# A change to a kernel

A Trainium2 kernel in raw Bass. Each change is traced through the code before it is run; then its result is given, and at the end why.

## The inputs

From the reference program:

~~~python
D_MODEL = 1024
BATCH = 1
SEQ = 128
DEPTH = 2
DEC_BATCH = 1
DEC_SEQ = 256
PAST_LEN = 128
GRID_W = 64
N_EVEN = (DEPTH + 1) // 2
N_ODD = DEPTH // 2
NORM_EPS = 1e-6
ROPE_BASE = 10000.0
HA = 4
DKA = 128
DVA = 128
GLA_CHUNK = 16
HB = 4
DKB = 128
DVB = 128
MLSTM_CHUNK = 64
HQ_C = 8
HKV_C = 2
G_C = HQ_C // HKV_C
HD_C = 64
WINDOW = 128
BAND_BLOCK = 128
H_D = 8
D_CQ = 384
D_C = 256
NOPE = 64
ROPE = 32
VD = 64
Q_BLOCK = 128
D_FF = -(-8 * D_MODEL // (3 * 256)) * 256
MIX_EVEN = HA * DVA + HB * DVB
MIX_ODD = HQ_C * HD_C + H_D * VD
EVEN_SPLITS = (HA * DKA, HA * DKA, HA * DKA, HA * DVA, HA * DVA, HB * DKB, HB * DKB, HB * DVB, HB * DVB, 4 * HB)
ODD_SPLITS = (HQ_C * HD_C, HKV_C * HD_C, HKV_C * HD_C, D_CQ, D_C, ROPE)
P_EVEN = sum(EVEN_SPLITS)
P_ODD = sum(ODD_SPLITS)
F32 = jnp.float32
kernel_name = 'hybrid_diffusion_prefix_trunk_step'
~~~

The reference program's inputs, by name, type and shape:

~~~text
x_prompt: float32 [1, 128, 1024]
x_sample: float32 [1, 256, 1024]
state_hgrn: float32 [1, 1, 2, 4, 128, 128]
state_mlstm_c: float32 [1, 1, 2, 4, 128, 128]
state_mlstm_n: float32 [1, 1, 2, 4, 128]
state_mlstm_m: float32 [1, 1, 2, 4]
cache_swa_k: float32 [1, 1, 128, 2, 64]
cache_swa_v: float32 [1, 1, 128, 2, 64]
cache_mla_ckv: float32 [1, 1, 128, 256]
cache_mla_krope: float32 [1, 1, 128, 32]
c: float32 [1, 1024]
c_ctx: float32 [1024]
w_in_even: float32 [1, 1024, 4624]
hgrn_lower_bounds: float32 [2, 2, 512]
hgrn_norm_g: float32 [1, 128]
mlstm_gate_bias: float32 [1, 4, 4]
mlstm_norm_g: float32 [1, 128]
w_out_even: float32 [1, 1024, 1024]
w_in_odd: float32 [1, 1024, 1440]
swa_sink: float32 [1, 8]
mla_q_norm_g: float32 [1, 384]
mla_w_uq: float32 [1, 384, 768]
mla_kv_norm_g: float32 [1, 256]
mla_w_uk: float32 [1, 256, 512]
mla_w_uv: float32 [1, 256, 512]
w_out_odd: float32 [1, 1024, 1024]
ada_w: float32 [2, 1024, 6144]
ada_b: float32 [2, 6144]
norm1_g: float32 [2, 1024]
norm2_g: float32 [2, 1024]
ffn_w1: float32 [2, 1024, 2816]
ffn_w3: float32 [2, 1024, 2816]
ffn_w2: float32 [2, 2816, 1024]
final_norm_g: float32 [1024]
~~~

## The kernel

This version passes the check below. Parts that the changes do not touch are left out, as marked.

~~~python
from contextlib import ExitStack
import numpy as np
import concourse.bass as bass
from concourse import mybir
F32 = mybir.dt.float32
F32R = mybir.dt.float32r
I32 = mybir.dt.int32
ALU = mybir.AluOpType
ACT = mybir.ActivationFunctionType
AX = mybir.AxisListType
P = 128
D = 1024
DT = D // P
TC = 128
TL = 256
T = TC + TL
NCH = T // P
H = 4
FF = 2816
FT = FF // P
WE = 4624
WO = 1440
EPS = 1e-6
HS = 8
TK = T + P
BIG = 1e30
TURN_LAG, VALUE_LAG = 2, 3
PR = 3
LEVELS = [0, 1, 2, 4, 8, 16, 32, 64]
TURN_HEADS = {2: (0, 1), 3: (2, 3, 4), 5: (5,), 7: (6,)}
ROWS = {}
# ... lines 32 to 37 left out
NROWS = _n
CONSTS = {}
# ... lines 40 to 44 left out
NCONST = _n
# ... lines 46 to 49 left out
NALL = _n
def shape_constants():
    out = np.zeros((P, NALL), np.float32)
    def put(name, value):
        a, k = CONSTS[name]
        out[:value.shape[0], a:a + k] = value.reshape(value.shape[0], k)
    put("ident", np.eye(P, dtype=np.float32))
    put("ones", np.ones((P, P), np.float32))
    put("strips", np.tile(np.eye(32, 2, dtype=np.float32), (4, 1)))
    pos = np.arange(TL)
    rows, cols = (pos // 64).astype(np.float32), (pos % 64).astype(np.float32)
    for name, d, n in (("swa", 64, 2), ("mla", 32, 4)):
        ax, half = d // 2, d // 4
# ... lines 63 to 74 left out
        put(name + "_cos", np.tile(cos, (n, 1)))
        put(name + "_sin", np.tile(sin, (n, 1)))
        put(name + "_turn", np.kron(np.eye(n, dtype=np.float32), turn))
    s, t = np.arange(P)[:, None], np.arange(P)[None, :]
    lv = [(s == t)] + [(s // (2 * L) == t // (2 * L)) & (s // L != t // L) for L in LEVELS[1:]]
# ... lines 80 to 87 left out
    rep[96:] = np.tile(np.eye(32, dtype=np.float32), (1, 4))
    put("rep", rep)
    return out
ADA_PLACES = {"start": 4, "norm0": 1, "hgrn_norm": 1, "mlstm": 4, "mlstm_norm": 1, "norm1": 1, "ffn0": 10,
              "norm2": 1, "norm3": 1}
assert sum(ADA_PLACES.values()) == 24
VADA, VADA_UP = 2 * ADA_PLACES["ffn0"], 12
VADA_AT_UP = {3 + 3 * n // 2: n for n in range(VADA_UP)}
VADA_AT_DOWN = {n: VADA_UP + n for n in range(VADA - VADA_UP)}
def ada_pairs(place):
    at = 0
    for name, n in ADA_PLACES.items():
        if name == place:
            return range(at, at + n)
        at += n
    raise KeyError(place)
# ... lines 104 to 106 left out
    def ada(place, pairs=None):
        units.extend((f"ada{p // 12}", 2 * (p % 12) + i, DT, 256)
                     for p in (ada_pairs(place) if pairs is None else pairs) for i in range(2))
# ... lines 110 to 141 left out
def build(nc, I, O):
    units = plan_units()
    RAW, SPLIT = 3, 2
# ... lines 145 to 150 left out
    with ctx:
        def sb(name, shape, dt=F32):
            return ctx.enter_context(nc.sbuf_tensor(name, shape, dt))
        def sem(name):
            return ctx.enter_context(nc.semaphore(name))
        X = sb("X", [P, DT, T])
# ... lines 157 to 180 left out
        def overlay(tensors):
            with ExitStack() as phase:
                return [phase.enter_context(nc.sbuf_tensor(n, s, dt)) for n, s, dt in tensors]
        xtok, vec_rows, ada_rows = overlay([
            ("xtok", [P, NCH, D], F32), ("vec_rows", [P, P], F32), ("ada_rows", [96, P], F32)])
        HB = [P, H, T]
        (q, PFSI, kf, kb, SF, PX, Qd, Kd, Am, S0, C0, va, vb, ga, E67, qm, km, tot, cols) = overlay(
            [("q", HB, F32), ("PFSI", [P, 2, H, T], F32)] + [(n, HB, F32) for n in ("kf", "kb", "SF", "PX", "Qd", "Kd")]
            + [("Am", [P, NCH, H, P], F32), ("S0", [P, 2, H, P], F32), ("C0", [P, 2, H, P + 1], F32),
               ("va", [P, NCH, 512], F32), ("vb", [P, NCH, H, P + 1], F32), ("ga", [P, NCH, 512], F32),
               ("E67", [P, 2, 512], F32), ("qm", HB, F32), ("km", HB, F32), ("tot", [P, 2, H], F32),
               ("cols", [P, 40], F32)])
        PF, SI = PFSI[:, 0], PFSI[:, 1]
# ... lines 194 to 210 left out
        def cst(name):
            a, k = CONSTS[name]
            return const[:, a:a + k] if a < NCONST else const_odd[:, a - NCONST:a - NCONST + k]
# ... lines 214 to 233 left out
        Aw = flat(Qd)[:, 0:1024].rearrange("p (b n) -> p b n", b=2)
        C_new = Am[:].rearrange("p c h t -> p (c h t)")[:, 0:8 * (P + 1)].rearrange("p (j v) -> p j v", j=8)
        G = gates[:, 0:48].rearrange("p (c j) -> p c j", c=NCH)
        LF = gates[:, 64:88].rearrange("p (c d h) -> p c d h", c=NCH, d=2)
        LE = gates[:, 96:120].rearrange("p (c d h) -> p c d h", c=NCH, d=2)
        GB = gates[:, 128:176].rearrange("p (c k h) -> p c k h", c=NCH, k=4)
# ... lines 240 to 244 left out
        m_rows = nc.dram_tensor("m_rows", (H, 2, 512), F32).ap()
        two_banks = [ctx.enter_context(nc.psum_tensor(f"banks{i}", [P, 1024], F32)) for i in range(4)]
        bank = [two_banks[i // 2][:, i % 2 * 512:i % 2 * 512 + 512] for i in range(8)]
        class Ring:
            def __init__(self, name, banks, places=bank):
                self.name, self.banks, self.n, self.at, self.places = name, banks, len(banks), {}, places
                self.done = sem(name + "_filled")
                self.free = [sem(f"{name}{b}_read") for b in banks]
            def fill(self, pe, key):
                m = self.at[key] = len(self.at)
                if m >= self.n:
                    pe.wait_ge(self.free[m % self.n], m // self.n)
                return self.places[self.banks[m % self.n]]
            def filled(self, eng, key):
                eng.wait_ge(self.done, self.at[key] + 1)
                return self.places[self.banks[self.at[key] % self.n]]
            def read(self, key):
                return self.free[self.at[key] % self.n]
            def was_read(self, eng, key):
                eng.wait_ge(self.read(key), self.at[key] // self.n + 1)
        dense = Ring("dense", [0, 1, 2])
        adas = Ring("ada", [3, 4])
        misc = Ring("misc", [5, 6, 7])
# ... lines 268 to 272 left out
        S = {}
        def signal(*names):
            for n in names:
                S[n] = sem(n)
# ... lines 277 to 304 left out
        def mix_part(h, tile):
            kind, part, j = tile
            base = 0 if kind == "swa" else 4
            return h[:, base + 2 * j:base + 2 * j + 2, 0:P] if part == "ctx" else h[:, base + j, P:T]
        def mix_bank(bk, tile):
            return bk[:, 0:2 * P].rearrange("p (j t) -> p j t", j=2) if tile[1] == "ctx" else bk[:, 0:2 * P]
        marks = {}
        def mark(mm, key):
            marks[key] = len(marks) + 1
            mm.then_inc(S["half_used"], 1)
# ... lines 315 to 321 left out
        def sides(ap, w):
            return ap.rearrange("p (x n) -> p x n", x=2)[:, :, 0:w]
        def sinks(ap, pairs):
            return ap.rearrange("p (x j) -> p x j", x=2)[:, :, pairs[0]:pairs[-1] + 1]
# ... lines 326 to 328 left out
        def _(pe):
            def raw_unit(u):
                pe.wait_ge(raw_in[u % RAW], raw_need[u])
                return raw[u % RAW][:, 0:2048].rearrange("p (k n) -> p k n", k=DT)
            def weight(u, kt, k, c, n=P):
                at = units[u][3] * k + c
                return w_hi[split_index[u] % SPLIT][:, at:at + n], w_lo[split_index[u] % SPLIT][:, at:at + n]
            def three(out, terms, first=True, last=True):
                for j, (s_hi, s_lo, m_hi, m_lo) in enumerate(terms):
                    pe.matmul(out, s_hi, m_hi, start=first and j == 0, stop=False)
                    pe.matmul(out, s_hi, m_lo, start=False, stop=False)
                    mm = pe.matmul(out, s_lo, m_hi, start=False, stop=last and j == len(terms) - 1)
                return mm
            def unit_ready(u):
                pe.wait_ge(S["lo_ready"], split_index[u] + 1)
            def features(key, u, c, k_tiles=DT, x=(h_hi, h_lo), n=T):
                out = dense.fill(pe, key)[:, 0:n]
                unit_ready(u)
                three(out, [(*weight(u, k_tiles, k, c), x[0][:, k, 0:n], x[1][:, k, 0:n]) for k in range(k_tiles)])\
                    .then_inc(dense.done, 1)
                release[u] = (dense.done, dense.at[key] + 1)
            def first_features(keys, u, ready):
                outs = [dense.fill(pe, key)[:, 0:T] for key in keys]
                unit_ready(u)
                for k in range(DT):
                    pe.wait_ge(S["h_ready"], ready + k + 1)
                    for i, out in enumerate(outs):
                        mm = three(out, [(*weight(u, DT, k, i * P), h_hi[:, k, :], h_lo[:, k, :])], k == 0, k == DT - 1)
                        if k == DT - 1:
                            mm.then_inc(dense.done, 1)
                release[u] = (dense.done, dense.at[keys[1]] + 1)
            def tokens(key, u, c, n, chunk, k_tiles=DT, x=(h_hi, h_lo), out=None, more=False, last=True):
                bk = dense.fill(pe, key) if out is None else out[0]
                at = 0 if out is None else out[1]
                unit_ready(u)
                terms = []
                for k in range(k_tiles):
                    w1, w2 = weight(u, k_tiles, k, c, n)
                    s = slice(chunk * P, chunk * P + P)
                    terms.append((x[0][:, k, s], x[1][:, k, s], w1, w2))
                for j, (s_hi, s_lo, m_hi, m_lo) in enumerate(terms):
# ... lines 370 to 376 left out
            def turn(ring, key, parts):
                bk = ring.fill(pe, key)
                for at, src in parts:
                    rows, cols = src.shape
                    tr = pe.transpose(bk[0:cols, at:at + rows], src, const[0:rows, 0:rows])
                tr.then_inc(ring.done, 1)
            def vada_half(n):
                p = first_vada + n // 2
                if n % 2 == 0:
                    vada_out[0] = adas.fill(pe, ("ada", p))
                pe.wait_ge(vada_in[n % 2], 16 * (n // 2 + 1))
                mm = strips(vada_out[0], n % 2, vada_raw[:, n % 2, :].rearrange("p (k n) -> p k n", k=DT))
                if n % 2:
                    mm.then_inc(adas.done, 1)
                else:
                    mm.then_inc(S["vada_half"], 1)
            vada_out = [None]
            def strips(out, i, w):
                for k in range(DT):
                    g = k % 4
                    mm = pe.matmul(out[32 * g:32 * g + 32, 256 * i:256 * i + 256], cond[:, k, :], w[:, k, :],
                                   start=i == 0 and k < 4, stop=k >= 4, skip_group_check=True)
                return mm
            columns_made = [0]
            def columns_to(end):
                while columns_made[0] < end:
                    p = columns_made[0]
                    out = adas.fill(pe, ("mod", p))
                    adas.was_read(pe, ("ada", p))
                    for j in range(4):
                        mm = pe.matmul(out[:, 2 * j:2 * j + 2], ada_row[:, p % 2, j * P:j * P + P], cst("strips"),
                                       start=j == 0, stop=True, skip_group_check=True)
                    mm.then_inc(adas.done, 1)
                    columns_made[0] += 1
# ... lines 411 to 425 left out
            def stat(n):
                out = misc.fill(pe, ("stat", n))
                for i in range(2):
                    pe.wait_ge(S["sq_ready"], 2 * n + i + 1)
                    mm = pe.matmul(out[:, 0:T], ones, sq[:, i, :], start=i == 0, stop=i == 1)
                mm.then_inc(misc.done, 1)
            def turn_y(m):
                dense.was_read(pe, ("down", 1, m))
                turn(misc, ("y", m), [(c * P, X[:, m, c * P:(c + 1) * P]) for c in range(NCH)])
            def out_projection(l, ready):
                first_features([("out", l, m) for m in range(2)], number[(f"out{l}", 0)], ready)
                for m in range(2, DT):
                    features(("out", l, m), number[(f"out{l}", m // 2)], m % 2 * P)
            def ffn(l, ready):
# ... lines 440 to 450 left out
                for m in range(DT):
                    out = dense.fill(pe, ("down", l, m))[:, 0:T]
                    for half in range(2):
                        u = number[(f"down{l}", 2 * m + half)]
                        unit_ready(u)
                        for k in range(11):
                            f = 11 * half + k
                            if m == 0:
                                pe.wait_ge(S["u_ready"], FT * l + f + 1)
                            mm = three(out, [(*weight(u, 11, k, 0), u_hi[:, f, :], u_lo[:, f, :])],
                                       f == 0, f == FT - 1)
                        if half == 0:
                            mark(mm, ("half", l, m))
                            release[u] = (S["half_used"], marks[("half", l, m)])
                    mm.then_inc(dense.done, 1)
                    release[u] = (dense.done, dense.at[("down", l, m)] + 1)
# ... lines 467 to 474 left out
            pe.wait_ge(S["const_in"], 16)
            pe.wait_ge(S["c_in"], 32)
            turn(misc, "cond", [(0, vec_rows[0:2 * DT, :])])
            misc.was_read(pe, "cond")
            modulation("start", range(0, 1))
            pe.wait_ge(S["x_in"], 32)
            for c in range(NCH):
                for g in range(2):
                    turn(dense, ("x", c, g), [(j * P, xtok[:, c, (4 * g + j) * P:(4 * g + j + 1) * P])
                                              for j in range(4)])
            pe.wait_ge(S["rows_in"], 16 * (len(ROWS) - 2))
            turn(misc, "vec", [(0, vec_rows[0:NROWS, :])])
            pe.wait_ge(S["adab_in"], 16)
            turn(misc, "ada_b", [(0, ada_rows[:, :])])
            pe.wait_ge(S["small_in"], 48)
            out = misc.fill(pe, "rowb")
            pe.matmul(out[:, 0:32], ones[0:1, :], row_in[:, :], start=True, stop=True).then_inc(misc.done, 1)
            modulation("start", range(1, 3))
            stat(0)
            modulation("start", range(3, 4))
            columns_to(4)
            in0 = lambda c: (number[("in0", c // 256)], c % 256)
            first_features([("in0", 0), ("in0", 1)], number[("in0", 0)], 0)
            for j in range(2, 12):
                features(("in0", j), *in0(j * P))
            def level(i):
                pe.wait_ge(S["level_ready"], i + 1)
                for c in range(NCH):
                    out = misc.fill(pe, ("level", i, c))
                    k_side, q_side = (km, q) if i == 0 else (Kd, Qd)
                    for h in range(H):
                        mm = pe.matmul(out[:, h * P:(h + 1) * P], k_side[:, h, c * P:(c + 1) * P],
                                       q_side[:, h, c * P:(c + 1) * P], start=h == 0, stop=h == H - 1,
                                       skip_group_check=True)
                    mm.then_inc(misc.done, 1)
            def gate_step(j):
                if j == 6:
                    u = number[("gates", 0)]
                    out = dense.fill(pe, "gate_rows")
                    unit_ready(u)
                    mm = three(out[0:16, 0:T], [(*weight(u, DT, k, 0, 16), h_hi[:, k, :], h_lo[:, k, :])
                                                for k in range(DT)])
                    mm.then_inc(dense.done, 1)
                    release[u] = (dense.done, dense.at["gate_rows"] + 1)
                elif j == 7:
                    dense.was_read(pe, "gate_rows")
                    turn(dense, "gates", [(16 * c, gate_rows[:, c * P:(c + 1) * P]) for c in range(NCH)])
                elif j == 9:
                    tri_f, tri_b = cst("tri_f"), cst("tri_b")
                    pe.wait_ge(S["gates_log"], 1)
                    out = dense.fill(pe, "B")
                    for d, tri, order in ((0, tri_f, (0, 1, 2)), (1, tri_b, (0, 2, 1))):
                        for i, c in enumerate(order):
                            o = out[:, (c * 2 + d) * 4:(c * 2 + d) * 4 + 4]
                            if i == 2:
                                pe.matmul(o, ones, LF[:, order[1], d, :], start=False, stop=False,
                                          skip_group_check=True)
                            mm = pe.matmul(o, tri, LF[:, c, d, :], start=d == 0 and c == 0, stop=True,
                                           skip_group_check=True)
                    mm.then_inc(dense.done, 1)
                elif 10 <= j < 13:
                    c = j - 10
                    dense.was_read(pe, "B")
                    turn(dense, ("rows", c), [(k * P, GB[:, c, k, :]) for k in range(4)])
                elif j == 16:
                    pe.wait_ge(S["rows_m"], 2)
                    turn(dense, "m_cols", [((c * 2 + d) * 4, row_M[:, d, c * P:(c + 1) * P])
                                           for c in range(NCH) for d in range(2)])
            def hgrn_end(j):
# ... lines 544 to 547 left out
                elif j == 15:
                    for i, c in enumerate((0, 0, 1, 2)):
                        misc.was_read(pe, ("kfin", i))
                        out = misc.fill(pe, ("kv", i))
                        for h in range(H):
                            mm = pe.matmul(out[:, h * P:(h + 1) * P], kt4[i][:, h * P:(h + 1) * P],
                                           va[:, c, h * P:(h + 1) * P], start=h == 0, stop=h == H - 1,
                                           skip_group_check=True)
                        mm.then_inc(misc.done, 1)
                    turn(misc, "k_tok", [(h * P, km[:, h, 0:P]) for h in range(H)])
                elif j == 17:
                    for c in range(NCH):
                        misc.was_read(pe, ("level", len(LEVELS) - 1, c))
                    for c in range(NCH):
                        if c == 1:
# ... lines 563 to 566 left out
                        for h in range(H):
                            o = out[:, h * P:(h + 1) * P]
                            t = slice(c * P, (c + 1) * P)
                            terms = [(Am[:, c, h, :], va[:, c, h * P:(h + 1) * P])]
                            if c:
                                terms.append((Qd[:, h, t], (S0 if c == 1 else S1)[:, 0, h, :]))
                                terms.append((Kd[:, h, t], (S1 if c == 1 else S0)[:, 1, h, :]))
                            for a, (s, m) in enumerate(terms):
                                mm = pe.matmul(o, s, m, start=h == 0 and a == 0,
                                               stop=h == H - 1 and a == len(terms) - 1, skip_group_check=True)
                        mm.then_inc(misc.done, 1)
            def modulation_half(p, i):
                u = number[(f"ada{p // 12}", 2 * (p % 12) + i)]
                if i == 0:
                    half_out[0] = adas.fill(pe, ("ada", p))
                mm = strips(half_out[0], i, raw_unit(u))
                if i == 0:
                    mark(mm, ("ada", p))
                    release[u] = (S["half_used"], marks[("ada", p)])
                else:
                    mm.then_inc(adas.done, 1)
                    release[u] = (adas.done, adas.at[("ada", p)] + 1)
            half_out = [None]
            for j in range(6, 18):
# ... lines 591 to 598 left out
                if j == 6:
                    level(0)
                    level(1)
                elif j < 13:
                    level(j - 5)
                gate_step(j)
                hgrn_end(j)
            def qk(h):
                bk = qks.fill(pe, h)
                for i, (s, t) in enumerate(((1, 2), (0, 0), (1, 1), (2, 2), (2, 1))):
                    mm = pe.matmul(bk[:, i * P:(i + 1) * P], km[:, h, s * P:(s + 1) * P], qm[:, h, t * P:(t + 1) * P],
                                   start=i in (0, 4), stop=i in (3, 4), skip_group_check=True)
                mm.then_inc(qks.done, 1)
            def states(j):
                bk = mix.fill(pe, ("X", j))
                if j < 2 * H:
                    h, d = j // 2, j % 2
                    for c in (1, 2):
                        mm = pe.matmul(bk[:, (c - 1) * (P + 1):c * (P + 1)], qm[:, h, c * P:(c + 1) * P], C0[:, d, h, :],
                                       start=c == 1, stop=c == 2, skip_group_check=True)
                if j:
                    pe.wait_ge(S["k_in_ready"], j)
                    mm = pe.matmul(bk[:, 2 * (P + 1):3 * (P + 1)], k_in[:, (j - 1) % 2, :], vb[:, 0, (j - 1) // 2, :],
                                   start=j == 2 * H, stop=True, skip_group_check=True)
                mm.then_inc(mix.done, 1)
            def inner(j):
                h, d = j // 2, j % 2
                bk = mix.fill(pe, ("num", j))
                pe.wait_ge(S["A_ready"], j + 1)
                blocks = ((1, 2), (0, 0), (1, 1), (2, 2)) if d == 0 else ((0, 0), (1, 1), (2, 2), (2, 1))
                for i, (s, t) in enumerate(blocks):
                    mm = pe.matmul(bk[:, t * (P + 1):(t + 1) * (P + 1)], Aw[:, j % 2, i * P:(i + 1) * P], vb[:, s, h, :],
                                   start=i == 0, stop=i == 3, skip_group_check=True)
                mm.then_inc(mix.done, 1)
            def turn_head(i):
                pe.wait_ge(S["ht_ready"], 8 + i + 1)
                src = o_hg if i < H else hm
                turn(mix, ("head", i), [(c * P, src[:, c, i % H, :]) for c in range(NCH)])
# ... lines 637 to 677 left out
            def rotate(key, matrix, src):
                out = misc.fill(pe, key)
                pe.matmul(out[:, 0:TL], matrix, src, start=True, stop=True).then_inc(misc.done, 1)
            for j in range(3):
                features(("cq", j), in1(3 + j // 2), j % 2 * P)
# ... lines 683 to 685 left out
            def norm_of(key, k_tiles, n0):
                out = misc.fill(pe, key)
                for k in range(k_tiles):
                    pe.wait_ge(S["cq_sq"], n0 + k + 1)
                    mm = pe.matmul(out[:, 0:T], ones, sq[:, k % 2, :], start=k == 0, stop=k == k_tiles - 1)
                    if k < k_tiles - 1:
                        mark(mm, (key, k))
                mm.then_inc(misc.done, 1)
# ... lines 694 to 701 left out
            out = misc.fill(pe, ("rep",))
            pe.matmul(out[:, 0:T], cst("rep")[96:128, :], krr[96:128, :], start=True, stop=True).then_inc(misc.done, 1)
            misc.was_read(pe, ("rep",))
            rotate(("rot", 5), turn_m, kr4[:, P:T])
# ... lines 706 to 731 left out
            def scores(n, job):
# ... lines 733 to 740 left out
                both = score.fill(pe, ("s", n))
                tq = slice(t * P, (t + 1) * P)
                if kind == "swa":
                    for i, j in enumerate(pairs):
                        for x in range(2):
                            mm = pe.matmul(both[:, 512 * x + i * nk:512 * x + i * nk + nk],
                                           qc[64 * x:64 * x + 64, j, tq], kT[64 * x:64 * x + 64, k0:k0 + nk],
                                           start=i == 0, stop=t == 0, skip_group_check=True)
                    if t:
                        for x in range(2):
                            at = 512 * x + (P if t == 1 else 0)
                            mm = pe.matmul(both[:, at:at + P], ident_r[:, :], band_r[:, t - 1, :],
                                           start=False, stop=True, skip_group_check=True)
                else:
                    for i, j in enumerate(pairs):
                        for x in range(2):
                            pe.matmul(both[:, 512 * x + i * nk:512 * x + i * nk + nk],
                                      qn[64 * x:64 * x + 64, j, tq], kn[64 * x:64 * x + 64, j, k0:k0 + nk],
                                      start=i == 0, stop=False, skip_group_check=True)
                    for i, j in enumerate(pairs):
                        if i:
# ... lines 762 to 764 left out
                        for x in range(2):
                            h = 2 * j + x
                            r = h % 4 * 32
                            mm = pe.matmul(both[:, 512 * x + i * nk:512 * x + i * nk + nk],
                                           qr[r:r + 32, h // 4, tq], kr4[r:r + 32, k0:k0 + nk],
                                           start=False, stop=True, skip_group_check=True, tile_position=(r, 0))
                mm.then_inc(score.done, 1)
            def turned(n, job):
                kind, part, pairs, t, k0, nk = job
                pe.wait_ge(S["p_ready"], n + 1)
                both = turned_in.fill(pe, ("pT", n))
                w = len(pairs) * nk
                for x in range(2):
                    for i in range(w // P):
                        at = 384 * x + i * P
                        tr = pe.transpose(both[:, 512 * x + i * P:512 * x + i * P + P], pr[:, n % PR, at:at + P], ident)
                tr.then_inc(turned_in.done, 1)
            def values(n, job):
# ... lines 783 to 787 left out
                for i, j in enumerate(pairs):
                    at = i * P if part == "ctx" else (t - 1) * P
                    for k in range(nk // P):
                        chunk = k0 // P + k
                        for x in range(2):
                            v = (vt[:, chunk, 64 * x:64 * x + 64] if kind == "swa"
                                 else vm[:, chunk, (2 * j + x) * 64:(2 * j + x) * 64 + 64])
                            mm = pe.matmul(pv_bank[0][64 * x:64 * x + 64, at:at + P], v,
                                           pT[:, n % 2, 384 * x + i * nk + k * P:384 * x + i * nk + (k + 1) * P],
                                           start=k == 0 and at == 0, stop=k == nk // P - 1, skip_group_check=True)
                if last:
                    mm.then_inc(pvs.done, 1)
# ... lines 800 to 818 left out
            for c in range(NCH):
                for i in range(2):
                    mm = pe.matmul(out[:, c:c + 1], sq[:, i, c * P:(c + 1) * P], ones[:, 0:1],
                                   start=c == 0 and i == 0, stop=i == 1, skip_group_check=True)
            mm.then_inc(misc.done, 1)
        @block.sync
        def _(sp):
# ... lines 826 to 831 left out
            for u, (name, i, kt, cols) in enumerate(units):
# ... lines 833 to 847 left out
                elif name[:4] == "down":
                    rows = slice(i % 2 * 11 * P, (i % 2 + 1) * 11 * P)
                    pieces_of = [(dst, k_first(I["ffn_w2"][int(name[4])][rows, i // 2 * P:(i // 2 + 1) * P]))]
                elif name == "gates":
# ... lines 852 to 856 left out
                elif name == "out1":
                    cols = slice(i * 256, i * 256 + 256)
                    swa = w["out1"][0:512, cols].rearrange("(x j e) n -> e x j n", x=2, j=4)
                    pieces_of = [(dst[64 * x:64 * x + 64, 0:4, :], swa[:, x]) for x in range(2)]
# ... lines 861 to 876 left out
        def _(pool):
            def mask_weights(first, end):
                for j in range(first, end):
                    d = j % 2
                    pool.wait_ge(S["weights_in"], 32)
                    e = weight_in[j][:, P:512] if d == 0 else weight_in[j][:, 0:T]
                    e = e.rearrange("p (i t) -> p i t", i=3)
                    big = cst("big_f" if d == 0 else "big_b").unsqueeze(1).to_broadcast([P, 3, P])
                    pool.tensor_tensor(e, e, big, ALU.add).then_inc(S["weights_masked"], 1)
            masked_after = {split_index[number[("in0", 17)]]: (0, 2 * H)}
# ... lines 887 to 900 left out
            def step(ins):
                own[0] += 1
                ins.then_inc(S["act_own"], 1)
                act.wait_ge(S["act_own"], own[0])
            def split_to(end):
                while split_at[0] < min(end, len(split_units)):
                    s = split_at[0]
                    u = split_units[s]
                    n = units[u][2] * units[u][3]
                    act.wait_ge(raw_in[u % RAW], raw_need[u])
                    if s >= SPLIT:
                        act.wait_ge(*release[split_units[s - SPLIT]])
                    act.activation(w_hi[s % SPLIT][:, 0:n], raw[u % RAW][:, 0:n], ACT.Copy)\
                        .then_inc(S["hi_ready"], 1)
                    split_at[0] += 1
            def ahead(name, i, last=None):
                s = split_index[number[(name, i)]]
                split_to(min(s + SPLIT, last if last is not None else s + SPLIT))
            def end_of(name, n):
                return split_index[number[(name, n - 1)]] + 1
            def evacuate(ring, key, dst, src, func=ACT.Copy, **kw):
                bk = ring.filled(act, key)
                act.activation(dst, src(bk), func, **kw).then_inc(ring.read(key), 1)
            def square(src, i):
                act.activation(sq[:, i % 2, :], src, ACT.Square).then_inc(S["cq_sq"], 1)
# ... lines 926 to 940 left out
            def out_projection(l, n):
                for m in range(DT):
                    ahead(f"out{l}", m // 2, end_of(f"up{l}", FT))
                split_to(split_index[number[(f"up{l}", 0)]] + SPLIT)
            def fetch_vada(step_key):
                if step_key in fetch_at:
                    n = fetch_at[step_key]
                    p = first_vada + n // 2
                    if n >= 2 and n % 2:
                        adas.filled(act, ("ada", p - 1))
                    elif n >= 2:
                        act.wait_ge(S["vada_half"], n // 2)
                    at = 256 * (2 * (p % 12) + n % 2)
                    act.dma_start(vada_raw[:, n % 2, :].rearrange("p (k n) -> p k n", k=DT),
                                  I["ada_w"][p // 12].rearrange("(k p) n -> p k n", p=P)[:, :, at:at + 256])\
                        .then_inc(vada_in[n % 2], 16)
# ... lines 957 to 977 left out
            def load_rows(name):
                at, k = ROWS[name]
                a = I[name]
                src = {1: lambda: a.rearrange("(r e) -> r e", e=P),
                       2: lambda: a.rearrange("n (r e) -> (n r) e", e=P),
                       3: lambda: a.rearrange("n d (r e) -> (n d r) e", e=P),
                       5: lambda: a.rearrange("b n d h e -> (b n d h) e")}[len(a.shape)]()
                act.dma_start(vec_rows[at:at + k, :], src)\
                    .then_inc(S["c_in" if name in ("c", "c_ctx") else "rows_in"], 16)
# ... lines 987 to 1075 left out
            def weights(j):
                d, h = j % 2, j // 2
                act.wait_ge(S["weights_masked"], j + 1)
                chunks = ((1, 0, P), (0, P, 2 * P), (1, 2 * P, T), (2, T, 512)) if d == 0 else \
                    ((0, 0, P), (1, P, 2 * P), (2, 2 * P, 512))
                for c, a, b in chunks:
                    e = act.activation(weight_in[j][:, a:b], weight_in[j][:, a:b], ACT.Exp, scale=-1.0, bias=GB[:, c, d, h:h + 1])
                e.then_inc(S["weights_exp"], 1)
# ... lines 1084 to 1096 left out
            def roots(ap, ready, done, n):
                act.wait_ge(S[ready], n)
                step(act.activation(ap, ap, ACT.Ln, bias=eps_col[:, :], scale=1.0 / P))
                act.activation(ap, ap, ACT.Exp, scale=-0.5).then_inc(S[done], 1)
            def head_high(i):
                bk = mix.filled(act, ("head", i))
                g = vec[:, ROWS["hgrn_norm_g" if i < H else "mlstm_norm_g"][0]:][:, 0:1]
                act.activation(h_hi[:, i, :], bk[:, 0:T], ACT.Copy, scale=g).then_inc(S["hhi_ready"], 1)
# ... lines 1105 to 1269 left out
        def _(dve):
# ... lines 1271 to 1273 left out
            def step(ins):
                own[0] += 1
                ins.then_inc(S["dve_own"], 1)
                dve.wait_ge(S["dve_own"], own[0])
            biases_made = [0]
            def biases_to(end):
                while biases_made[0] < end:
                    p = biases_made[0]
                    l, t = p // 12, 4 * (p % 12)
                    bk = adas.filled(dve, ("mod", p))
                    dve.tensor_tensor(mod[:, l, t:t + 4, :], bk[:, 0:8].rearrange("p (j c) -> p j c", c=2),
                                      ada_b_col[:, 48 * l + t:48 * l + t + 4].unsqueeze(2).to_broadcast([P, 4, 2]),
                                      ALU.add).then_inc(adas.read(("mod", p)), 1)
                    adas.was_read(dve, ("mod", p))
                    biases_made[0] += 1
            def modulation(place, pairs=None):
                for p in (ada_pairs(place) if pairs is None else pairs):
                    bk = adas.filled(dve, ("ada", p))
                    if ("mod", p - 2) in adas.at:
                        adas.filled(dve, ("mod", p - 2))
                    dve.tensor_copy(ada_row[:, p % 2, :], bk[:, :]).then_inc(adas.read(("ada", p)), 1)
                    biases_to(p)
            def gains(n):
                l, k = n // 2, 1 + 3 * (n % 2)
                step(dve.tensor_scalar(gain[:, n], mod[:, l, 8 * k:8 * k + 8, :], 1.0, None, ALU.add))
                g = vec[:, ROWS[f"norm{n % 2 + 1}_g"][0] + 8 * l:][:, 0:8]
                step(dve.tensor_tensor(gain[:, n], gain[:, n], g.unsqueeze(2).to_broadcast([P, 8, 2]), ALU.mult))
            def norm(n, base, place):
                l, k = n // 2, 3 * (n % 2)
                def low(m):
                    dve.wait_ge(S["hhi_ready"], base + m + 1)
                    for c, a, b in ((1, 0, TC), (0, TC, T)):
                        ins = dve.scalar_tensor_tensor(h_lo[:, m, a:b], ht[:, m % 2, a:b], mod[:, l, 8 * k + m, c:c + 1],
                                                       h_hi[:, m, a:b].bitcast(F32), ALU.add, ALU.subtract)
                    ins.then_inc(S["h_ready"], 1)
# ... lines 1309 to 1334 left out
            def take_y(m):
                if m == 0:
                    dve.wait_ge(S["g_in"], 16)
                bk = misc.filled(dve, ("y", m))
                f = slice(m * P, (m + 1) * P)
                dve.tensor_tensor(y_tok[:, :, f], bk[:, 0:T].rearrange("p (c e) -> p c e", c=NCH),
                                  y_g[:, f].unsqueeze(1).to_broadcast([P, NCH, P]), ALU.mult)\
                    .then_inc(misc.read(("y", m)), 1)
            def residual(key, n, l, m, k):
                bk = dense.filled(dve, key)
                for c, a, b in ((1, 0, TC), (0, TC, T)):
                    ins = dve.scalar_tensor_tensor(X[:, m, a:b], bk[:, a:b], mod[:, l, 8 * k + m, c:c + 1],
                                                   X[:, m, a:b], ALU.mult, ALU.add)
                ins.then_inc(dense.read(key), 1)
                dense.was_read(dve, key)
                add_squares(n, m)
            def ffn(l):
                def low_u(f):
                    dve.wait_ge(S["uhi_ready"], FT * l + f + 1)
                    dve.tensor_tensor(u_lo[:, f, :], uf[:, f % 2, :], u_hi[:, f, :].bitcast(F32), ALU.subtract)\
                        .then_inc(S["u_ready"], 1)
# ... lines 1356 to 1393 left out
            bk = misc.filled(dve, "vec")
            dve.tensor_copy(vec[:, :], bk[:, 0:NROWS]).then_inc(misc.read("vec"), 1)
            bk = misc.filled(dve, "ada_b")
            dve.tensor_copy(ada_b_col[:, :], bk[:, 0:96]).then_inc(misc.read("ada_b"), 1)
            bk = misc.filled(dve, "rowb")
            dve.tensor_copy(rowb[:, :], bk[:, 0:32]).then_inc(misc.read("rowb"), 1)
            misc.was_read(dve, "rowb")
            step(dve.tensor_scalar(neg_sink[:, :], rowb[:, 0:8], -1.0, None, ALU.mult))
            modulation("start", range(1, 2))
            dense.was_read(dve, ("x", NCH - 1, 1))
            for m in range(DT):
                add_squares(0, m)
            modulation("start", range(2, 4))
            biases_to(4)
            gains(0)
            norm(0, 0, None)
            b0, b1 = col("hgrn_lower_bounds")[:, 0:8], col("hgrn_lower_bounds")[:, 8:16]
            step(dve.tensor_tensor(bound_exp[:, 2, :], b0, b1, ALU.max))
            dve.tensor_tensor(bound_exp[:, 0, :], b0, bound_exp[:, 2, :], ALU.subtract)
            dve.tensor_tensor(bound_exp[:, 1, :], b1, bound_exp[:, 2, :], ALU.subtract).then_inc(S["bounds_ready"], 1)
            dve.wait_ge(S["bounds_exp"], 1)
            step(dve.tensor_tensor(bound_exp[:, 2, :], bound_exp[:, 0, :], bound_exp[:, 1, :], ALU.add))
            step(dve.reciprocal(bound_exp[:, 2, :], bound_exp[:, 2, :]))
            step(dve.tensor_tensor(lb[:, :], bound_exp[:, 0, :], bound_exp[:, 2, :], ALU.mult))
            step(dve.tensor_scalar(oml[:, :], lb[:, :], -1.0, 1.0, ALU.mult, ALU.add))
            dve.memset(vb[:, :, :, :], 1.0).then_inc(S["ones_in"], 1)
            at = ROWS["state_mlstm_n"][0]
            dve.tensor_copy(C0[:, :, :, P:P + 1], vec[:, at:at + 8].rearrange("p (d h e) -> p d h e", d=2, e=1))\
                .then_inc(S["n0_in"], 1)
            dve.memset(SF[:], 1.0)
            step(dve.memset(PX[:], 1.0))
            def odd(t, h, side):
                return t[:, h, :].rearrange("p (n two) -> p n two", two=2)[:, :, side]
            for d, (f, k) in enumerate(((PF, kf), (SI, kb))):
                for h in range(H):
                    j = 4 * d + h
                    dense.was_read(dve, ("in0", 4 + j))
                    step(dve.tensor_scalar(f[:, h, :], f[:, h, :], oml[:, j:j + 1], lb[:, j:j + 1], ALU.mult, ALU.add))
                    step(dve.tensor_scalar(k[:, h, :], f[:, h, :], -1.0, 1.0, ALU.mult, ALU.add))
                    near, far, product = (1, 0, SF) if d == 0 else (0, 1, PX)
                    if d:
                        ins = dve.tensor_tensor(km[:, h, :], kf[:, h, :], kb[:, h, :], ALU.add)
                        if h == H - 1:
                            ins.then_inc(S["level_ready"], 1)
                    else:
                        dense.was_read(dve, ("in0", h))
                    dve.tensor_copy(odd(Kd, h, far), odd(k, h, far))
                    ins = dve.tensor_tensor(odd(Qd, h, near), odd(q, h, near), odd(f, h, near), ALU.mult)
                    if j == 2 * H - 1:
                        ins.then_inc(S["level_ready"], 1)
                    dve.tensor_copy(odd(product, h, far), odd(f, h, near))
                    step(dve.tensor_tensor(odd(f, h, near), odd(f, h, near), odd(f, h, far), ALU.mult))
            dve.wait_ge(S["rest_in"], 16)
            lv = cst("levels")
            def gate_step(i):
                G5 = G.rearrange("p c (d k h) -> p c d k h", d=2, k=2)
                if i == 1:
                    bk = dense.filled(dve, "gates")
                    dve.tensor_tensor(G, bk[:, 0:48].rearrange("p (c j) -> p c j", c=NCH),
                                      rowb[:, 8:24].unsqueeze(1).to_broadcast([P, NCH, 16]), ALU.add)\
                        .then_inc(dense.read("gates"), 1)
                    dense.was_read(dve, "gates")
                    dve.engine_nop().then_inc(S["gates_ready"], 1)
                    step(dve.tensor_scalar(LF, G5[:, :, :, 1, :], 0.0, None, ALU.min))
                elif i == 2:
                    dve.wait_ge(S["gates_abs"], 1)
                    dve.tensor_tensor(LF, LF, LE, ALU.subtract).then_inc(S["gates_log"], 1)
                elif i == 3:
                    bk = dense.filled(dve, "B")
                    B4 = bk[:, 0:24].rearrange("p (c d h) -> p c d h", c=NCH, d=2)
                    dve.tensor_copy(GB[:, :, 2:4, :], B4)
                    dve.tensor_tensor(GB[:, :, 0:2, :], G5[:, :, :, 0, :], B4, ALU.subtract).then_inc(dense.read("B"), 1)
                elif 4 <= i < 7:
                    c = i - 4
                    bk = dense.filled(dve, ("rows", c))
                    b4 = bk[0:4, :].rearrange("p (k t) -> p k t", k=4)
                    dve.tensor_copy(row_M[:, :, c * P:(c + 1) * P], b4[:, 0:2])
                    dve.tensor_copy(row_B[:, :, c * P:(c + 1) * P], b4[:, 2:4]).then_inc(dense.read(("rows", c)), 1)
# ... lines 1472 to 1476 left out
                        r = row_M[:, d, lo:hi]
                        if d:
                            r = r[:, ::-1]
                        ins = dve.tensor_tensor_scan(r, r, r, m0, ALU.max, ALU.max)
                step(ins)
                step(dve.tensor_tensor(row_B, row_B, row_M, ALU.add))
                for d, t in ((0, P - 1), (1, 0)):
                    dve.tensor_copy(m_out[:, d:d + 1], row_B[:, d, t:t + 1]).then_inc(S["rows_m"], 1)
            for i, L in enumerate(LEVELS):
                if i >= 2:
                    misc.filled(dve, ("level", i - 1, 2))
                    halves = lambda t: flat(t).rearrange("p (n two l) -> p n two l", two=2, l=L)
                    (qv, fv, sv, kfv, kbv, sfv, pxv, qdv, kdv) = (halves(t) for t in
                                                                 (q, PF, SI, kf, kb, SF, PX, Qd, Kd))
                    A, B = 0, 1
                    mul = lambda o, a, b: dve.tensor_tensor(o, a, b, ALU.mult)
                    mul(qdv[:, :, B, :], qv[:, :, B, :], fv[:, :, B, :])
                    mul(qdv[:, :, A, :], qv[:, :, A, :], sv[:, :, A, :])
                    mul(kdv[:, :, A, :], kfv[:, :, A, :], sfv[:, :, A, :])
                    mul(kdv[:, :, B, :], kbv[:, :, B, :], pxv[:, :, B, :]).then_inc(S["level_ready"], 1)
                    n = 1536 // (2 * L)
                    wide = lambda v: v.to_broadcast([P, n, L])
                    mul(sfv[:, :, A, :], sfv[:, :, A, :], wide(fv[:, :, B, L - 1:L]))
                    step(mul(pxv[:, :, B, :], pxv[:, :, B, :], wide(sv[:, :, A, 0:1])))
                    n = 1536 // (2 * L)
                    wide = lambda v: v.to_broadcast([P, n, L])
                    mul(fv[:, :, B, :], fv[:, :, B, :], wide(fv[:, :, A, L - 1:L]))
                    step(mul(sv[:, :, A, :], sv[:, :, A, :], wide(sv[:, :, B, 0:1])))
                for c in range(NCH):
                    bk = misc.filled(dve, ("level", i, c))
                    b3 = bk[:, :].rearrange("p (h t) -> p h t", h=H)
                    mask = lv[:, i * P:(i + 1) * P].unsqueeze(1).to_broadcast([P, H, P])
                    if i == 0:
                        dve.tensor_tensor(Am[:, c], b3, mask, ALU.mult).then_inc(misc.read(("level", i, c)), 1)
                        misc.was_read(dve, ("level", i, c))
                    else:
                        dve.copy_predicated(Am[:, c], mask.bitcast(I32), b3).then_inc(misc.read(("level", i, c)), 1)
                gate_step(i - 1)
            step(dve.tensor_tensor(SF[:, :, 0:2 * P], SF[:, :, 0:2 * P], kf[:, :, 0:2 * P], ALU.mult))
            dve.tensor_tensor(PX[:, :, 0:P], PX[:, :, 0:P], kb[:, :, 0:P], ALU.mult).then_inc(S["kfin_ready"], 1)
            dve.tensor_tensor(PX[:, :, 2 * P:T], PX[:, :, 2 * P:T], kb[:, :, 2 * P:T], ALU.mult)\
                .then_inc(S["kfin_ready"], 1)
            dve.tensor_copy(tot[:, 0, :], PF[:, :, 2 * P - 1])
            dve.tensor_copy(tot[:, 1, :], SI[:, :, 2 * P])
            for o, f in ((Qd, PF), (Kd, SI)):
                dve.tensor_tensor(o[:, :, P:T], q[:, :, P:T], f[:, :, P:T], ALU.mult).then_inc(S["qi_ready"], 1)
            running_max()
            dve.wait_ge(S["state_in"], 16)
            for d in range(2):
                bk = misc.filled(dve, ("kv", 2 + d))
                for h in range(H):
                    ins = dve.scalar_tensor_tensor(S1[:, d, h, :], S0[:, d, h, :], tot[:, d, h:h + 1], bk[:, h * P:(h + 1) * P],
                                                   ALU.mult, ALU.add)
                ins.then_inc(misc.read(("kv", 2 + d)), 1)
            modulation("norm0")
            bk = dense.filled(dve, "m_cols")
            mc = bk[:, 0:24].rearrange("p (c d h) -> p c d h", c=NCH, d=2)
            dve.tensor_tensor(em, GB[:, :, 2:4, :], mc, ALU.add).then_inc(S["m_cols"], 1)
            m0 = rowb[:, 24:32].rearrange("p (d h) -> p d h", d=2).unsqueeze(1).to_broadcast([P, NCH, 2, H])
            dve.tensor_tensor(ss, m0, mc, ALU.subtract).then_inc(S["m_cols"], 1)
            dve.wait_ge(S["m_cols"], 2)
            dve.engine_nop().then_inc(dense.read("m_cols"), 1)
            for c in range(NCH):
                bk = misc.filled(dve, ("hg_o", c))
                dve.tensor_copy(o_hg[:, c], bk[:, :].rearrange("p (h v) -> p h v", h=H))\
                    .then_inc(misc.read(("hg_o", c)), 1)
            def weights(j):
# ... lines 1544 to 1586 left out
            def scale_head(i):
                h = i % H
                for c in range(NCH):
                    if i < H:
                        ins = dve.scalar_tensor_tensor(o_hg[:, c, h, :], o_hg[:, c, h, :], rms_hg[:, c, h:h + 1],
                                                       gate_hg[:, c, h, :], ALU.mult, ALU.mult)
                    else:
                        ins = dve.scalar_tensor_tensor(hm[:, c, h, :], hm[:, c, h, :], rms_ml[:, h, c:c + 1],
                                                       gate_ml[:, c, h, :], ALU.mult, ALU.mult)
                ins.then_inc(S["ht_ready"], 1)
            def head_low(i):
                dve.wait_ge(S["hhi_ready"], 8 + i + 1)
                bk = mix.filled(dve, ("head", i))
                g = col("hgrn_norm_g" if i < H else "mlstm_norm_g")
                dve.scalar_tensor_tensor(h_lo[:, i, :], bk[:, 0:T], g, h_hi[:, i, :].bitcast(F32), ALU.mult, ALU.subtract)\
                    .then_inc(mix.read(("head", i)), 1)
                mix.was_read(dve, ("head", i))
                dve.engine_nop().then_inc(S["h_ready"], 1)
            def sum_head(h):
                dve.wait_ge(S["ml_sq"], h + 1)
                dve.tensor_reduce(rms_ml[:, h], ml_sq[:, h], AX.X, ALU.add).then_inc(S["ml_sum"], 1)
# ... lines 1608 to 1732 left out
_INS = ["x_prompt", "x_sample", "state_hgrn", "state_mlstm_c", "state_mlstm_n", "state_mlstm_m",
# ... lines 1734 to 1737 left out
_OUTS = [(1, TC, D), (1, TL, D), (1, 1, 2, H, P, P), (1, 1, 2, H, P, P), (1, 1, 2, H, P), (1, 1, 2, H),
         (1, 1, TC, 2, 64), (1, 1, TC, 2, 64), (1, 1, TC, 256), (1, 1, TC, 32)]
def kernel(**inputs):
# ... lines 1741 to 1744 left out
    for name in _INS + ["shape_constants"]:
        a = np.ascontiguousarray(inputs[name] if name in inputs else shape_constants())
        arrays[f"in_{name}"] = a
        I[name] = nc.dram_tensor(f"in_{name}", a.shape, mybir.dt.from_np(a.dtype), kind="ExternalInput").ap()
    for i, shape in enumerate(_OUTS):
        O.append(nc.dram_tensor(f"out_{i}", shape, F32, kind="ExternalOutput").ap())
# ... lines 1751 to 1754 left out
~~~

## The check

Each version is built for the chip and then run in the instruction-level simulator with its race detector on. The run must end, and the outputs must be finite and agree with the reference within bounds. A version can fail by a data race, a semaphore race, a deadlock, NaN or inf, wrong values, a read of memory that it has not written, or a refusal by the build. The simulator fills memory that was never written with NaN and refuses most reads of bytes that still belong to an earlier tile. The race detector takes semaphore waits and drains, with what follows from them, as order. Queue order serves between TensorE's matmuls and transposes, except in the row-tile case below; on another engine it does not order a compute instruction's write after an earlier compute instruction's read, whatever the distance. It also counts as data races, when nothing orders them, two engines on one PSUM bank and 32-partition quadrant, reads included; two matmuls from different row tiles of one tiling mode into one bank and quadrant; and two Pool instructions in which different Q7 cores both read or both write the same 16 partitions, the cores being counted from each operand's start partition. A wait on an engine's compute instruction covers its earlier compute instructions. Most reads of SBUF or PSUM bytes last written under another tensor's name are refused, padding included.

## Change 1, to the kernel above

~~~diff
--- before.py
+++ after.py
@@ -502,10 +502,14 @@
                 for c in range(NCH):
                     out = misc.fill(pe, ("level", i, c))
                     k_side, q_side = (km, q) if i == 0 else (Kd, Qd)
+                    half = P // 2
                     for h in range(H):
-                        mm = pe.matmul(out[:, h * P:(h + 1) * P], k_side[:, h, c * P:(c + 1) * P],
-                                       q_side[:, h, c * P:(c + 1) * P], start=h == 0, stop=h == H - 1,
-                                       skip_group_check=True)
+                        for x in range(2):
+                            y = 1 - x if i == len(LEVELS) - 1 else x
+                            mm = pe.matmul(out[half * x:half * x + half, h * P + half * y:h * P + half * y + half],
+                                           k_side[:, h, c * P + half * x:c * P + half * x + half],
+                                           q_side[:, h, c * P + half * y:c * P + half * y + half],
+                                           start=h == 0, stop=h == H - 1, skip_group_check=True)
                     mm.then_inc(misc.done, 1)
             def gate_step(j):
                 if j == 6:
@@ -1421,6 +1425,7 @@
             dve.tensor_copy(C0[:, :, :, P:P + 1], vec[:, at:at + 8].rearrange("p (d h e) -> p d h e", d=2, e=1))\
                 .then_inc(S["n0_in"], 1)
             dve.memset(SF[:], 1.0)
+            dve.memset(Am[:], 0.0)
             step(dve.memset(PX[:], 1.0))
             def odd(t, h, side):
                 return t[:, h, :].rearrange("p (n two) -> p n two", two=2)[:, :, side]
@@ -1506,11 +1511,7 @@
                     bk = misc.filled(dve, ("level", i, c))
                     b3 = bk[:, :].rearrange("p (h t) -> p h t", h=H)
                     mask = lv[:, i * P:(i + 1) * P].unsqueeze(1).to_broadcast([P, H, P])
-                    if i == 0:
-                        dve.tensor_tensor(Am[:, c], b3, mask, ALU.mult).then_inc(misc.read(("level", i, c)), 1)
-                        misc.was_read(dve, ("level", i, c))
-                    else:
-                        dve.copy_predicated(Am[:, c], mask.bitcast(I32), b3).then_inc(misc.read(("level", i, c)), 1)
+                    dve.copy_predicated(Am[:, c], mask.bitcast(I32), b3).then_inc(misc.read(("level", i, c)), 1)
                 gate_step(i - 1)
             step(dve.tensor_tensor(SF[:, :, 0:2 * P], SF[:, :, 0:2 * P], kf[:, :, 0:2 * P], ALU.mult))
             dve.tensor_tensor(PX[:, :, 0:P], PX[:, :, 0:P], kb[:, :, 0:P], ALU.mult).then_inc(S["kfin_ready"], 1)
~~~

### Trace

1. The hunks, in order.
   - Hunk 1, TensorE, `level(i)`: each `[128 x 128]` product per head becomes two products with 64-column stationary and moving operands. Outputs go to partitions `64x:64x+64` and columns `h*128 + 64y`, with `y = x` except `y = 1-x` at `i == 7`. It touches `misc` banks 5, 6, 7 and operands `km, q, Kd, Qd`.
   - Hunk 2, VectorE: `dve.memset(Am[:], 0.0)` between the memsets of `SF` and `PX`.
   - Hunk 3, VectorE: level 0 loses `tensor_tensor(... ALU.mult)` and `misc.was_read(dve, ("level", i, c))`. All levels use `copy_predicated`.

2. Does the chosen half cover each mask? `LEVELS` has 8 entries. Level 0 is `s == t`, inside blocks (0,0) and (1,1). Levels 1 to 6 have L = 1 to 32. The mask asks `s // (2 * L) == t // (2 * L)`, and 2L is at most 64 and divides 64, so s and t stay in one 64-half. Level 7 has L = 64: `s // 64 != t // 64`, so only the off-diagonal blocks count. There `y = 1 - x` gives (0,1) and (1,0). With s on the output partition and t on the column, x selects the k slice and y the q slice, matching the output address. For h = 3, x = 1, i = 7 the output is `[64:128, 384:448]`, stationary tokens c*128+64 to c*128+127, moving tokens c*128 to c*128+63. Every selected element is freshly computed.

3. Are the operands legal? Stationary is `[128, 64]`, moving `[128, 64]`, output `[64, 64]`. The contraction is the full 128 rows, so there is one row tile. The output starts at partition 0 or 64, both legal column tile positions. `values` writes `pv_bank[0][64 * x:64 * x + 64, ...]` in the same form. Column tiles on disjoint partitions of one bank are not a row-tile conflict.

4. Does a second `start` destroy a sum? By the Trainium skill's PSUM page, `first_mm` clears bits over the 2 KiB bank in only the 32-partition quadrants written. At h = 0, x = 0 clears quadrants 0 and 1; x = 1 clears quadrants 2 and 3. For h = 1 to 3 `start` is false, the columns are new since the clear, and the write overwrites. Each 64x64 region gets one matmul, so no partial sum can be lost. Both halves have `stop` at h = 3.

5. Does the one increment cover both halves? `mm.then_inc(misc.done, 1)` sits on h = 3, x = 1, the last of eight. The TensorE page states matmuls complete in program order. The count stays one per fill, so `filled` thresholds are unchanged.

6. Who uses the bytes of `Am` when the memset runs? The first overlay is `xtok` 12288, `vec_rows` 512 and `ada_rows` 512 bytes per partition, 13312 in all. In the second overlay, `q` takes 6144, `PFSI` 12288 and six tensors 36864, so `Am` begins 55296 bytes after the overlay start, if both begin at the same place. They do not meet. `C_new` is a view of `Am` itself for the later mLSTM phase. The only printed TensorE read in this phase is at j == 17, after the last level's read. The memset is therefore the first access.

7. Is the memset complete before level 0 modifies `Am`? The next instruction is `step(dve.memset(PX[:], 1.0))`, which waits on `dve_own`. A wait on an engine's compute instruction covers its earlier compute instructions. The fp32 memset is on VectorE in SBUF, and no space is added.

8. Does removing `was_read` leave the level 0 write of `Am[:, c]` unordered with level 1's read and write? Printed `misc` fills: cond m=0, vec 1, ada_b 2, rowb 3, stat 4. Level 0 takes m = 5, 6, 7 and level 1 takes m = 8, 9, 10, since `level(0)` and `level(1)` are adjacent at j == 6. Fill m = 8 waits `free[2] >= 2`. Its increments are m = 2 and m = 5, and the latter is the level 0, c = 0 `copy_predicated`. Level 1 on VectorE then executes `misc.filled(dve, ("level", 1, 0))`, a wait for that matmul group. The chain is VectorE completion, TensorE wait, TensorE completion, VectorE wait. The same holds for m = 9 on `free[0] >= 3` and m = 10 on `free[1] >= 3`. Semaphore consequences count as order, so the removed wait was redundant for `Am`.

9. Middle and last levels: level 4 is filled at j == 9 and level 7 at j == 12. Each group of three follows the previous three in a ring of three where no other misc fill intervenes. Part of `hgrn_end` is left out. Either way, a bank's next fill waits for its last read, and the rest of this chain is untouched by the diff.

10. Did the removed wait guard anything else? At i == 1 nothing but the copies runs. At i == 2 the writes into `Qd` and `Kd` follow `misc.filled(dve, ("level", i - 1, 2))`, so the level 1 matmuls are done. `SF`, `PX`, `PF` and `SI` were settled by earlier `step` calls. Nothing else depended on the wait.

11. What does `copy_predicated` read in the halves that no matmul writes? `b3` spans all 128 partitions and 512 columns. Level 0, c = 0 lands on m = 5, bank 7. Printed earlier misc writes there are only `ada_b`, columns 0:96. Block partitions 0:64, columns 192:256 then has no printed writer and holds NaN. The old `tensor_tensor` multiply would have turned NaN times 0 into NaN. The new instruction takes `b3` only where the mask is nonzero, and the mask is zero there. `Am` keeps 0.0 from the memset, so no NaN reaches `Am`.

12. Could the read itself be refused? Banks 5 to 7 belong to the persistent `banks2` and `banks3`, so the bytes are under no other tensor's name. The fill with NaN is how an unwritten read normally shows, and here the predicate discards it. Yet the access formally covers unwritten PSUM, and a check on input operands would stop at this instruction. The printed lines do not settle that, so it remains the open risk.

13. Do later levels leak stale data? At level 7, diagonal blocks in the bank hold older finite values. The level 7 mask is zero there. `Am` elements accumulate across levels without overlap: diagonal, then six within-half masks, then the cross-half mask. Level 0 copying instead of multiplying by the boolean `(s == t)` gives the same diagonal, with zeros from the memset in place of the products. The bitcast of 1.0 is nonzero.

14. Weighing: coverage, accumulation bits, ring counts and the `Am` ordering all close. The riskiest new access is the level 0 `copy_predicated` from bank 7 over blocks that nothing has written. It is closed in value by the zero mask and `dve.memset(Am[:], 0.0)`, and less firmly as a bare access. The forecast is a pass, with the unwritten-PSUM read as the main alternative.

Verdict before the run: it passes the check (chance of passing: 66 in 100).

### Result

The version read memory that it had not written, or went out of bounds.

~~~text
RuntimeError: Attempt to read data for psum tensor banks3 (id: 4) accessed memory that's partially uninitialized
~~~

## Trying a fix

Steps 11 and 12 found it: `banks3` holds banks 6 and 7, and level 0's `copy_predicated` takes all of `b3` although the half products leave blocks unwritten there. The zero mask discards values without excusing the read, so the copy must name only the two written blocks.

~~~diff
--- before.py
+++ after.py
@@ -1511,6 +1511,10 @@
                     bk = misc.filled(dve, ("level", i, c))
                     b3 = bk[:, :].rearrange("p (h t) -> p h t", h=H)
-                    mask = lv[:, i * P:(i + 1) * P].unsqueeze(1).to_broadcast([P, H, P])
-                    dve.copy_predicated(Am[:, c], mask.bitcast(I32), b3).then_inc(misc.read(("level", i, c)), 1)
+                    for p0 in (0, 64):
+                        f0 = 64 - p0 if i == len(LEVELS) - 1 else p0
+                        mask = lv[p0:p0 + 64, i * P + f0:i * P + f0 + 64].unsqueeze(1).to_broadcast([64, H, 64])
+                        ins = dve.copy_predicated(Am[p0:p0 + 64, c, :, f0:f0 + 64], mask.bitcast(I32),
+                                                  b3[p0:p0 + 64, :, f0:f0 + 64])
+                    ins.then_inc(misc.read(("level", i, c)), 1)
                 gate_step(i - 1)
             step(dve.tensor_tensor(SF[:, :, 0:2 * P], SF[:, :, 0:2 * P], kf[:, :, 0:2 * P], ALU.mult))
~~~

Each copy now reads a 64-partition, 64-column block per head that its own level's matmuls wrote, crossed at level 7 as in `level(i)`. The masks select nothing elsewhere. One increment on the second copy keeps the ring counts and covers the first copy. What remains is a fault hidden so far, such as the half-width matmuls' values or the slicing of the broadcast mask; both look sound. Chance of passing: 88 in 100.

The patched version passed the check.

The run confirms that reading just the written blocks closes the fault, with the half-width matmuls and the removed `was_read` kept; the patched version was not run on a chip. It cures the fault for all levels and chunks and adds no wait. It gives up one copy per chunk for two. Whether the same read would also have been refused at chunks 1 and 2, the runs do not show.

## Why change 1 failed

The rule comes from the check: most reads of memory that the version has not written fail, this `copy_predicated`'s read of `b3` among them, whatever the mask then keeps. Before the change, the four heads' full `[128 x 128]` products together wrote all 128 partitions and 512 columns of the bank, so the reader's full width was covered. On a chip (not run) the extra PSUM bytes would be older contents, which the Trainium skill's PSUM page says persist. By the code's zero mask they are discarded, so only the check objects.

The trace in hindsight. Step 12 went wrong. Step 11 had the right bank, the right unwritten block and the right instruction. Step 12 then said "The printed lines do not settle that, so it remains the open risk", and step 14 ranked it below a pass. The assumption was that the check judges by NaN reaching a result: "the predicate discards it".

The check lists NaN and "a read of memory that it has not written" as separate failures. Its list settled the case before the run.

Step 11's remark that `Am` keeps 0.0 is right about values but does not answer the read. The recounts in step 8 (`free[2] >= 2`, `free[0] >= 3`, `free[1] >= 3`) and step 6 (55296 bytes) hold. The coverage argument of steps 2 and 13 also stands, and the patched version relies on it.

To carry over. When a matmul is narrowed to part of a PSUM bank, compare every reader's full operand range with what has been written in that bank by its first use. A predicate mask that discards the rest does not stop this simulator from counting it as read.
